# A change to a kernel

A Trainium2 kernel in Tile for eight cores. Each change is traced through the code before it is run; then its result is given, and at the end why.

## The inputs

From the reference program:

~~~python
D_MODEL = 1024
BATCH = 1
SEQ = 256
DEPTH = 2
CTX_LEN = 256
GRID_W = 64
EPS = 1e-6
NEG = -1e30
LB_FLOOR = 1e-30
ML_HEADS = 4
ML_HD = 96
ML_W = ML_HEADS * ML_HD
ML_CHUNK = 64
M_INIT = -1e30
HG_HEADS = 4
HG_DV = 64
HG_DK = 128
HG_W = HG_HEADS * HG_DV
HG_FW = HG_HEADS * HG_DK
HG_CHUNK = 32
DA_HEADS = 4
DA_HD = 48
DA_VD = 2 * DA_HD
DA_W = DA_HEADS * DA_VD
Q_BLOCK = 128
ROPE_BASE = 10000.0
D_MIX = ML_W + HG_W + DA_W
D_FF = ((8 * D_MODEL + 3 * 256 - 1) // (3 * 256)) * 256
IN_SIZES = (ML_W, ML_W, ML_W, ML_W, 2 * ML_HEADS, 2 * ML_HEADS,
            HG_FW, 2 * HG_FW, HG_W, HG_W,
            2 * DA_HEADS * DA_HD, 2 * DA_HEADS * DA_HD, DA_W)
D_IN = sum(IN_SIZES)
kernel_name = 'hybrid_mlstm_hgrn2_diffattn_dit_block'
_drawn_inputs = setup_float32
def setup_float32(seed: int = 0) -> dict:
    key = jax.random.key(0)
    ks = jax.random.split(key, 24)
    f32 = jnp.float32
    L = DEPTH
    D = D_MODEL
    def nrm(k, shape, s):
        return s * jax.random.normal(k, shape, f32)
    return {
        'x': nrm(ks[0], (BATCH, SEQ, D), 1.0),
        'c': nrm(ks[1], (BATCH, D), 1.0),
        'ctx': nrm(ks[2], (BATCH, CTX_LEN, D), 1.0),
        'c_ctx': nrm(ks[3], (D,), 1.0),
        'w_ada': nrm(ks[4], (L, D, 6 * D), 0.5 * D ** -0.5),
        'b_ada': nrm(ks[5], (L, 6 * D), 0.02),
        'g_pre_mix': 1.0 + nrm(ks[6], (L, D), 0.1),
        'g_post_mix': 1.0 + nrm(ks[7], (L, D), 0.1),
        'g_pre_ffn': 1.0 + nrm(ks[8], (L, D), 0.1),
        'g_post_ffn': 1.0 + nrm(ks[9], (L, D), 0.1),
        'w_in': nrm(ks[10], (L, D, D_IN), D ** -0.5),
        'b_in': nrm(ks[11], (L, D_IN), 0.02),
        'w_out': nrm(ks[12], (L, D_MIX, D), D_MIX ** -0.5),
        'ml_f_bias': jnp.linspace(3.0, 6.0, 2 * ML_HEADS, dtype=f32)[None] + nrm(ks[13], (L, 2 * ML_HEADS), 0.1),
        'ml_norm': 1.0 + nrm(ks[14], (L, ML_W), 0.1),
        'hg_lb': nrm(ks[15], (L, 2 * HG_FW), 1.0),
        'hg_norm': 1.0 + nrm(ks[16], (L, HG_W), 0.1),
        'da_lambda': nrm(ks[17], (L, 4, DA_HD), 0.1),
        'da_norm': 1.0 + nrm(ks[18], (L, DA_VD), 0.1),
        'w_ffn_gate': nrm(ks[19], (L, D, D_FF), D ** -0.5),
        'w_ffn_up': nrm(ks[20], (L, D, D_FF), D ** -0.5),
        'w_ffn_down': nrm(ks[21], (L, D_FF, D), D_FF ** -0.5),
    }
def setup_float32(seed=0):
    import zlib
    import numpy as np
    out = dict(_drawn_inputs(seed))
    spreads = {}
    factors = {}
    for name, (base, spread) in spreads.items():
        noise = np.random.default_rng([zlib.crc32(name.encode()), seed]).standard_normal(out[name].shape)
        drawn = base * np.exp(spread * noise) if base else spread * noise
        out[name] = jnp.asarray(drawn.astype(out[name].dtype))
    for name, factor in factors.items():
        out[name] = (out[name] * factor).astype(out[name].dtype)
    return out
def setup_inputs():
    return {k: jnp.asarray(v).astype(jnp.bfloat16) for k, v in setup_float32(0).items()}
~~~

## The kernel

This version passes the check below. Parts that the changes do not touch are left out, as marked.

~~~python
import math
import numpy as np
import ml_dtypes
import concourse.bass as bass
import concourse.tile as tile
from concourse import mybir
from concourse.kernels.custom_comms.mesh import (
    tile_mesh_allgather_device,
    tile_mesh_alltoall_device,
)
BF = mybir.dt.bfloat16
F32 = mybir.dt.float32
I8 = mybir.dt.int8
A = mybir.AluOpType
AF = mybir.ActivationFunctionType
AX = mybir.AxisListType
GROUPS = [list(range(8))]
EPS = 1e-6
NEG = -1e30
EXP_SET = "natural_log_exp_and_others"
SILU_SET = "silu_and_others"
CLAMP = -43.0
LN_S = -57.0 * math.log(2.0)
O_MQ, O_MK, O_MV, O_MO = 0, 384, 768, 1152
O_I, O_F = 1536, 1544
O_HQ, O_HF, O_HI, O_HG = 1552, 2064, 3088, 3344
O_DQ, O_DK, O_DV = 3600, 3984, 4368
LEVELS = (1, 2, 4, 8, 16, 32, 64)
C_MK, C_DK, C_MQ, C_DQ, C_HQ = 0, 96, 192, 288, 384
C_F, C_T, C_OG = 512, 768, 1028
N_WIN = 1188
T_MV, T_G, T_HI, T_DV = 0, 96, 100, 164
def input_shard_spec():
    full = ("core_a", "core_b", "hbm")
    return {
        "w_ada": (None, None, full),
        "b_ada": (None, full),
        "w_ffn_gate": (None, None, full),
        "w_ffn_up": (None, None, full),
        "w_ffn_down": (None, full, None),
    }
# ... lines 42 to 83 left out
def kernel(tc, ins, outs):
    nc = tc.nc
    V, S, G, PE, SP = nc.vector, nc.scalar, nc.gpsimd, nc.tensor, nc.sync
    out = outs[0]
    K = _consts()
# ... lines 89 to 96 left out
    with (
        tc.sbuf_pool(name="pers", bufs=1) as pers,
        tc.sbuf_pool(name="work", bufs=2) as work,
        tc.psum_pool(name="p_att", bufs=3) as p_att,
        tc.psum_pool(name="p_hg", bufs=2) as p_hg,
        tc.psum_pool(name="p_g", bufs=2) as p_g,
        tc.psum_pool(name="p_sm", bufs=1) as p_sm,
    ):
        cnt = [0]
        def T(shape, dt=F32, name=None):
            cnt[0] += 1
            nm = (name or "t") + str(cnt[0])
            return pers.tile(shape, dt, name=nm, tag=nm)
        def W(shape, dt, tag, bufs=None):
            cnt[0] += 1
            kw = {} if bufs is None else {"bufs": bufs}
            return work.tile(shape, dt, name=tag + str(cnt[0]), tag=tag, **kw)
        def PB(pool, shape, dt=F32):
            cnt[0] += 1
            return pool.tile(shape, dt, name="ps" + str(cnt[0]), tag=pool.name)
        turn = [0]
        def PS(shape, dt=F32):
            turn[0] += 1
            return PB((p_att, p_hg, p_g, p_att)[turn[0] % 4], shape, dt)
        def PT(shape, dt=BF):
            return PB(p_sm, shape, dt)
        S.preload_act_table_set(EXP_SET)
        wada = [pers.tile([128, 8, 768], BF, name="wada0", tag="ffn"), None]
# ... lines 125 to 132 left out
        R_ADA = 64
# ... lines 134 to 142 left out
        def warm(lhsT, n, rhs=None):
            ps = PS([128, 512])
            r = ident[:].unsqueeze(1).to_broadcast([128, 4, 128]) if rhs is None else rhs
            for _ in range(n):
                PE.matmul(ps[:, 0:r.free_size()], lhsT=lhsT, rhs=r, start=True, stop=True)
# ... lines 148 to 150 left out
        def win_seg(l, c, n, src):
            SP.dma_start(out=win[l][:, :, c:c + n], in_=ins["w_in"][l].rearrange("(k p) c -> p k c", p=128)[:, :, src])
        SEGS = dict(mv=(C_T + T_MV, 96, O_MV), hi=(C_T + T_HI, 64, O_HI), dv=(C_T + T_DV, 96, O_DV),
                    f0=(C_F, 128, O_HF), f1=(C_F + 128, 128, O_HF + 512), mk=(C_MK, 96, O_MK), mq=(C_MQ, 96, O_MQ), hq=(C_HQ, 128, O_HQ),
                    dk=(C_DK, 96, O_DK), dq=(C_DQ, 96, O_DQ), mo=(C_OG, 96, O_MO), hg=(C_OG + 96, 64, O_HG))
        def load_win(l, names, after=None):
            for nm in names:
                c, n, o = SEGS[nm]
                if after is not None:
                    G.tensor_copy(out=win[l][0:1, 0, c:c + 1], in_=after)
                win_seg(l, c, n, ds(sp_h * n + o, n))
        def load_wif(l):
            SP.dma_start(out=wif[:, l], in_=ins["w_in"][l].rearrange("(k p) c -> p k c", p=128)[:, :, O_I:O_I + 16])
        def win_gates(l):
            d = win[l]
            wv = wif[:, l].rearrange("p k (x q) -> p k x q", x=2)
            V.tensor_copy(out=d[:, :, C_T + T_G:C_T + T_G + 4:2], in_=wv[:, :, :, ds((1 - v_g) * 4 + v_h, 1)].rearrange("p k x q -> p k (x q)"))
            V.tensor_copy(out=d[:, :, C_T + T_G + 1:C_T + T_G + 4:2], in_=wv[:, :, :, ds(v_pid, 1)].rearrange("p k x q -> p k (x q)"))
        WIN_0 = ("mv", "hi")
        WIN_1 = ("dv", "f0", "f1", "mk", "mq", "hq", "dk", "dq", "mo", "hg")
        WIN_A = ("mv", "hi", "dv", "dk", "dq", "mk", "mq", "hq")
        WIN_B = ("mo", "hg", "f0", "f1")
        load_wif(0)
        load_win(0, WIN_0)
        BM, BD, BH, BV, BI, BFB, NB = 0, 384, 672, 1056, 1184, 1200, 1208
# ... lines 176 to 179 left out
        brow_all = pers.tile([1, 2, 4752], BF, name="brow_all", tag="wa")
# ... lines 181 to 183 left out
        def load_wout(l, after=None):
            w = ins["w_out"][l]
            wout.append(pers.tile([128, 4, 2, 1024], BF, name="wout%d" % l, tag="wout"))
# ... lines 187 to 195 left out
        def load_ffn(l, after=None):
            ffn = pers.tile([128, 2 * 8 * 352 + 3 * 1024], BF, name="ffn%d" % l, tag="ffn")
# ... lines 198 to 206 left out
            SP.dma_start(out=wd[l][0:96, 2, :], in_=ins["w_ffn_down"][l, 256:352])
        p_c = PT([128, 16])
        PE.transpose(p_c[:], crow[:], ident[0:16, 0:16])
        cv = T([128, 16], F32, "cv")
# ... lines 211 to 217 left out
        cols = T([128, 76], F32, "cols")
        p_rows = PT([128, 76])
        PE.transpose(p_rows[:], rows[0:76, :], ident[0:76, 0:76])
        V.tensor_copy(out=cols[:], in_=p_rows[:])
# ... lines 222 to 225 left out
        def ada(l, then=None):
            ps = PT([128, 6, 2], F32)
            for j in range(6):
                for k in range(8):
# ... lines 230 to 297 left out
                else:
                    S.activation(out=dst, in_=src, func=AF.Identity,
                                 scale=mod0["a1"][:, k, sec:sec + 1], bias=mod0["s1"][:, k, sec:sec + 1])
        ones_bf = T([128, 128], BF, "ones")
        V.memset(ones_bf[:], 1.0)
        ones_f = T([128, 128], F32, "onesf")
        G.memset(ones_f[:], 1.0)
        ident_f = T([128, 128], F32, "identf")
        G.tensor_copy(out=ident_f[:], in_=ident[:])
        neg_i = T([128, 128], BF, "negi")
        V.tensor_scalar(out=neg_i[:], in0=ident[:], scalar1=-1.0, scalar2=None, op0=A.mult)
        mm = T([128, 2, 128], F32, "mm")
        G.tensor_tensor(out=mm[:], in0=tri[:, 0:2, :], in1=ident_f[:].unsqueeze(1).to_broadcast([128, 2, 128]), op=A.add)
        G.tensor_scalar(out=mm[:], in0=mm[:], scalar1=-1.0, scalar2=-NEG, op0=A.add, op1=A.mult)
        for l in range(2):
            for c, o, x, n in ((BM, 0, 4, 96), (BH, O_HQ, 3, 128), (BV, O_HI, 2, 64), (BD, O_DQ, 3, 96)):
                src = brow_all[:, l, o:o + 4 * x * n].rearrange("a (x h n) -> a x h n", x=x, h=4)
                G.tensor_copy(out=brow[:, l, c:c + x * n].rearrange("a (x n) -> a x n", x=x),
                              in_=src[:, :, ds(g_h, 1), :].rearrange("a x h n -> a x (h n)"))
        G.tensor_copy(out=brow[:, :, BI:BI + 16], in_=brow_all[:, :, O_I:O_I + 16])
        trow = T([1, 2, 260], BF, "trow")
        frow = T([1, 2, 2], BF, "frow")
        orow = T([1, 2, 160], BF, "orow")
        G.tensor_copy(out=trow[:, :, T_MV:T_MV + 96], in_=brow[:, :, BM + 192:BM + 288])
        G.tensor_copy(out=trow[:, :, T_HI:T_HI + 64], in_=brow[:, :, BV:BV + 64])
        G.tensor_copy(out=trow[:, :, T_DV:T_DV + 96], in_=brow[:, :, BD + 192:BD + 288])
        G.tensor_copy(out=orow[:, :, 0:96], in_=brow[:, :, BM + 288:BM + 384])
        G.tensor_copy(out=orow[:, :, 96:160], in_=brow[:, :, BV + 64:BV + 128])
        bi = brow[:, :, BI:BI + 16].rearrange("a l (x q) -> a l x q", x=2)
        fb = brow[:, :, BFB:BFB + 8]
        for d, q in ((0, (1 - g_g) * 4 + g_h), (1, g_pid)):
            G.tensor_copy(out=trow[:, :, T_G + d:T_G + 4:2], in_=bi[:, :, :, ds(q, 1)].rearrange("a l x q -> a l (x q)"))
            G.tensor_copy(out=frow[:, :, d:d + 1], in_=fb[:, :, ds(q, 1)])
        p_b = PS([128, 2, 5])
        V.memset(p_b[:], 0.0)
        for l in range(2):
            for i, (o, n) in enumerate(((BM + 96, 96), (BD + 96, 96), (BM, 96), (BH, 128), (BD, 96))):
                PE.matmul(p_b[0:n, l, i:i + 1], lhsT=brow[:, l, o:o + n], rhs=ones_bf[0:1, 0:1], start=True, stop=True)
        bcols = T([128, 2, 5], F32, "bcols")
        V.tensor_copy(out=bcols[:], in_=p_b[:])
        wada[1] = pers.tile([128, 8, 768], BF, name="wada1", tag="wa")
        SP.dma_start(out=wada[1][:], in_=ins["w_ada"][1].rearrange("(k p) c -> p k c", p=128))
        load_wout(0)
        load_ffn(0)
        gain = T([128, 2, 256], F32, "gain")
        neglam = T([128, 2], F32, "neglam")
        lam_init = [0.8 - 0.6 * math.exp(-0.3 * l) for l in range(2)]
        def small_rows():
            for l in range(2):
                G.dma_start(out=lbrow[0:1, l], in_=ins["hg_lb"][l].rearrange("(d h p) -> h d p", d=2, h=4)[ds(g_h, 1)])
            G.dma_start(out=grow[0:1, :, 0:96], in_=ins["ml_norm"][:, ds(g_h * 96, 96)].unsqueeze(0))
            G.dma_start(out=grow[0:1, :, 96:160], in_=ins["hg_norm"][:, ds(g_h * 64, 64)].unsqueeze(0))
            G.dma_start(out=grow[0:1, :, 160:256], in_=ins["da_norm"][:, :].unsqueeze(0))
            G.dma_start(out=lrow[:], in_=ins["da_lambda"][:, :, :].unsqueeze(0))
            p_gn = PT([128, 512], F32)
            PE.matmul(p_gn[:], lhsT=ones_bf[0:1, :], rhs=grow[:].rearrange("a l c -> a (l c)"), start=True, stop=True)
            V.tensor_copy(out=gain[:].rearrange("p l c -> p (l c)"), in_=p_gn[:])
            lprod = W([1, 2, 2, 48], F32, "ta")
            lv = lrow[:].rearrange("a l (u w) d -> a l u w d", w=2)
            for l in range(2):
                V.tensor_tensor(out=lprod[:, l], in0=lv[:, l, :, 0, :], in1=lv[:, l, :, 1, :], op=A.mult)
            lsum = T([1, 4], F32, "lsum")
            V.reduce_sum(out=lsum[:], in_=lprod[:].rearrange("a l u d -> a (l u) d"), axis=AX.X)
            S.activation(out=lsum[:], in_=lsum[:], func=AF.Exp)
            lam_r = T([1, 2], F32, "lamr")
            V.tensor_tensor(out=lam_r[:], in0=lsum[:, 0:4:2], in1=lsum[:, 1:4:2], op=A.subtract)
            for l in range(2):
                V.tensor_scalar(out=lam_r[:, l:l + 1], in0=lam_r[:, l:l + 1], scalar1=lam_init[l], scalar2=None, op0=A.add)
            p_l = PT([128, 2], F32)
            PE.matmul(p_l[:], lhsT=ones_f[0:1, :], rhs=lam_r[:], start=True, stop=True)
            V.tensor_scalar(out=neglam[:], in0=p_l[:], scalar1=-1.0, scalar2=None, op0=A.mult)
            for l in range(2):
                V.tensor_scalar(out=gain[:, l, 160:256], in0=gain[:, l, 160:256], scalar1=1.0 - lam_init[l], scalar2=None, op0=A.mult)
        neg_row = T([1, 128], BF, "negrow")
        V.memset(neg_row[:], -1.0)
        def lower_bounds():
            p = PT([128, 256], F32)
            PE.matmul(p[:], lhsT=ones_bf[0:1, :], rhs=lbrow[:, 1].rearrange("a d c -> a (d c)"), start=True, stop=False)
            PE.matmul(p[:], lhsT=neg_row[:], rhs=lbrow[:, 0].rearrange("a d c -> a (d c)"), start=False, stop=True)
            o = T([128, 2, 256], F32, "lbo")
            e = W([128, 256], F32, "ta")
            d = W([128, 256], F32, "tb")
            V.tensor_copy(out=d[:], in_=p[:])
            S.activation(out=e[:], in_=d[:], func=AF.Abs)
            S.activation(out=e[:], in_=e[:], func=AF.Exp, scale=-1.0)
            S.activation(out=e[:], in_=e[:], func=AF.Ln, bias=1.0)
            V.scalar_tensor_tensor(out=o[:, 0], in0=d[:], scalar=0.0, in1=e[:], op0=A.min, op1=A.subtract)
            S.activation(out=o[:, 0], in_=o[:, 0], func=AF.Exp)
            V.tensor_scalar(out=o[:, 0], in0=o[:, 0], scalar1=1e-30, scalar2=None, op0=A.max)
            V.scalar_tensor_tensor(out=o[:, 1], in0=d[:], scalar=0.0, in1=e[:], op0=A.max, op1=A.add)
            V.tensor_scalar(out=o[:, 1], in0=o[:, 1], scalar1=-1.0, scalar2=LN_S, op0=A.mult, op1=A.add)
            v = o[:].rearrange("p x (d c) -> p x d c", d=2)
            return v[:, 0], v[:, 1]
        ysends = [T([128, 8, 2, 32], BF, "ysend"), T([128, 8, 2, 32], BF, "ysend")]
        for t in ysends:
            G.memset(t[:], 0.0)
        lbs = {}
        def rstd_cols(dst, src, n):
            S.activation(out=dst, in_=src, func=AF.Ln, scale=1.0 / n, bias=eps_t[:])
            S.activation(out=dst, in_=dst, func=AF.Exp, scale=-0.5)
        xres = T([128, 8, 2, 32], F32, "xres")
        ENG = {mybir.EngineType.PE, mybir.EngineType.DVE, mybir.EngineType.Activation}
        def bsum(sq):
            pss = PB(p_sm, [128, 32])
            for k in range(8):
                PE.matmul(pss[:], lhsT=ones_bf[:], rhs=sq[:, k, :], start=(k == 0), stop=(k == 7))
            return pss
        def bsum_rstd(pss):
            r = W([128, 32], F32, "rstdw", 3)
            S.activation(out=r[:], in_=pss[:], func=AF.Ln, scale=1.0 / 1024, bias=eps_t[:])
            S.activation(out=r[:], in_=r[:], func=AF.Exp, scale=-0.5)
            return r[:].unsqueeze(1).to_broadcast([128, 8, 32])
        def sec(m, i):
            return m[:, :, i].unsqueeze(2).to_broadcast([128, 8, 32])
        def chain(z, gg, a, s, i, dst, n_warm=0):
            pz = PB(p_g, [128, 8, 32])
            z(pz)
            yield
            sq = W([128, 8, 32], BF, "sq", 2)
            S.activation(out=sq[:], in_=pz[:], func=AF.Square)
            zg = W([128, 8, 32], F32, "zg2", 2)
            V.tensor_tensor(out=zg[:], in0=pz[:], in1=sec(gg, i), op=A.mult)
            pss = bsum(sq)
            yield
            r = bsum_rstd(pss)
            V.tensor_tensor(out=zg[:], in0=zg[:], in1=r, op=A.mult)
            V.tensor_tensor(out=xres[:, :, i, :], in0=xres[:, :, i, :], in1=zg[:], op=A.add)
            if a is None:
                return
            yield
            sq = W([128, 8, 32], BF, "sq", 2)
            S.activation(out=sq[:], in_=xres[:, :, i, :], func=AF.Square)
            xg = W([128, 8, 32], F32, "zg2", 2)
            V.tensor_tensor(out=xg[:], in0=xres[:, :, i, :], in1=sec(a, i), op=A.mult)
            pss = bsum(sq)
            if n_warm:
                warm(ident[:], 6, flat3(sq[:]))
            yield
            r = bsum_rstd(pss)
            V.tensor_tensor(out=xg[:], in0=xg[:], in1=r, op=A.mult)
            h = W([128, 8, 32], BF, "h2")
            V.tensor_tensor(out=h[:], in0=xg[:], in1=sec(s, i), op=A.add)
            if n_warm:
                warm(ident[:], max(0, n_warm - 6), flat3(h[:]))
            tile_mesh_allgather_device(tc, flat4(dst[:]), flat3(h[:]), "R p f -> S p R f", replica_groups=GROUPS)
            yield
        def run(*gens):
            for g in gens:
                for _ in g:
                    pass
        flat3 = lambda ap: ap.rearrange("p k t -> p (k t)")
        flat4 = lambda ap: ap.rearrange("p r k t -> p r (k t)")
        halls = {}
        def out_proj(l, i, ymix):
            m = mods[l]
            def z(pz):
                for j in range(8):
                    for x in range(8):
                        PE.matmul(pz[:, j, :], lhsT=wout[l][:, x // 2, x % 2, j * 128:j * 128 + 128], rhs=ymix[:, x // 2, x % 2, :],
                                  start=(x == 0), stop=(x == 7))
            halls[i] = W([128, 8, 8, 32], BF, ("q0", "q3")[i], 1)
            return chain(z, m["gg1"], m["a2"], m["s2"], i, halls[i], 14 if l == 1 else 6 * (1 - i))
        def ffn_steps(l, i):
# ... lines 461 to 466 left out
            def gate_up(f):
                fw = 128 if f < 2 else 96
                pgus[f] = PB(p_att, [128, 2, 256])
                for x, wt in enumerate((wg[l], wu[l])):
                    for k in range(8):
                        PE.matmul(pgus[f][0:fw, x, :], lhsT=wt[:, k, f * 128:f * 128 + fw], rhs=hall[:, :, k, :], start=(k == 0), stop=(k == 7))
# ... lines 473 to 484 left out
            def silu_post(f):
                fw = 128 if f < 2 else 96
                if l == 0:
                    V.tensor_tensor(out=sgs[f], in0=sgs[f], in1=pgus[f][0:fw, 0, :], op=A.mult)
                V.tensor_tensor(out=act[0:fw, f, :], in0=sgs[f], in1=pgus[f][0:fw, 1, :], op=A.mult)
            zs = W([128, 8, 8, 32], BF, ("q1", "q4")[i], 1)
            pds = []
            def down(jj, q, fs):
                j = 2 * jj + q
                for f in fs:
                    fw = 128 if f < 2 else 96
                    PE.matmul(pds[jj][:, q, :], lhsT=wd[l][0:fw, f, j * 128:j * 128 + 128], rhs=act[0:fw, f, :], start=(f == 0), stop=(f == 2))
            def down_start():
                pds.extend(PB(p, [128, 2, 256]) for p in (p_hg, p_hg, p_g, p_att))
                for jj in range(4):
                    down(jj, 0, (0, 1))
# ... lines 501 to 508 left out
            def send():
                zr = zrs[i] = W([128, 8, 8, 32], BF, ("q2", "q5")[i], 1)
                if l == 1:
                    tc.keep_in_program_order(S.preload_act_table_set(EXP_SET))
                    warm(ident[:], 12, zs[:, :, 7, :])
                tile_mesh_alltoall_device(tc, flat4(zr[:]), flat4(zs[:]), replica_groups=GROUPS)
            return gate_up, silu_pre, silu_post, down_start, down_end, send, zs
        def ffn(l, i):
            gu, pre, post, start, end, send, _ = ffn_steps(l, i)
            gu(0), pre(0), gu(1), pre(1), post(0), gu(2), pre(2), post(1), post(2)
            start()
            for jj in range(4):
                end(jj)
            send()
        zrs = {}
        def ffn_out(l, i):
            def z(pz):
                for r in range(8):
                    PE.matmul(flat3(pz[:]), lhsT=ident[:], rhs=flat3(zrs[i][:, r]), start=(r == 0), stop=(r == 7))
            if l == 1:
                return chain(z, mods[l]["gg2"], None, None, i, None)
            halls[i] = W([128, 8, 8, 32], BF, ("q0", "q3")[i], 1)
            return chain(z, mods[l]["gg2"], mods[1]["a1"], mods[1]["s1"], i, halls[i])
        def next_input(i):
            src = halls[i][:].rearrange("p r k c -> p k r c")
            dst = hT0[:].rearrange("p k a (r c) -> p k a r c", c=32)
            for tile, g in ((1 + i, v_g), (3 * i, 1 - v_g)) if i == 1 else ((3 * i, 1 - v_g), (1 + i, v_g)):
                for kh in range(2):
                    kk = slice(4 * kh, 4 * kh + 4)
                    V.tensor_copy(out=dst[:, kk, tile], in_=src[:, kk, ds(g * 4, 4), :])
        def mixers(l, hT, after_projections=None):
# ... lines 540 to 544 left out
            def proj(pool, c, n, mov, nt):
                ps = PB(pool, [128, 512])
                for k in range(8):
                    PE.matmul(ps[0:n, 0:nt], lhsT=w[:, k, c:c + n], rhs=mov(k), start=(k == 0), stop=(k == 7))
                return ps
# ... lines 550 to 564 left out
            def rope_raw(ps, bias, n):
                raw = W([96, 512], BF, "draw")
                S.activation(out=raw[:, 0:n], in_=ps[0:96, 0:n], func=AF.Identity, bias=bias)
                return raw
            def roped(raw, n, m, r0, dst):
                pr = PB(p_hg, [128, 256])
                PE.matmul(pr[0:96, 0:m], lhsT=perm[:], rhs=raw[:, 0:m], start=True, stop=True)
                ta = W([96, 256], F32, "ta")
# ... lines 573 to 578 left out
            def p_t(a):
                ps = PB(p_att, [128, 260])
                for k in range(8):
                    PE.matmul(ps[:], lhsT=hT[:, k, a, :], rhs=w[:, k, C_T:C_T + 260], start=(k == 0), stop=False)
                PE.matmul(ps[:, T_G + 2:T_G + 4], lhsT=ones_bf[0:1, :], rhs=frow[:, l, :], start=False, stop=False)
                PE.matmul(ps[:], lhsT=ones_bf[0:1, :], rhs=trow[:, l, :], start=False, stop=True)
                V.tensor_copy(out=gsel[:, a, :], in_=ps[:, T_G:T_G + 4])
                S.activation(out=tm[:, a, :], in_=ps[:], func=AF.Copy)
            lfh = W([128, 2, 2, 4], BF, "lfh", 1)
            def log_forget():
                fx = gsel[:, :, 2:4]
                lf = W([128, 2, 4], F32, "lf", 1)
                t1 = W([128, 4, 2], F32, "gt1", 1)
                V.scalar_tensor_tensor(out=t1[:], in0=fx, scalar=-1.0, in1=fx, op0=A.mult, op1=A.max)
                S.activation(out=t1[:], in_=t1[:], func=AF.Exp, scale=-1.0)
                S.activation(out=t1[:], in_=t1[:], func=AF.Ln, bias=1.0)
                V.scalar_tensor_tensor(out=lf[:].rearrange("p d a -> p a d"), in0=fx, scalar=0.0, in1=t1[:], op0=A.min, op1=A.subtract)
                V.tensor_copy(out=lfh[:, 0], in_=lf[:])
                V.tensor_tensor(out=lfh[:, 1], in0=lf[:], in1=lfh[:, 0], op=A.subtract)
            def p_f(b):
                ps = PB(p_hg, [128, 2, 256])
                for q in range(2):
                    a = 2 * b + q
                    for k in range(8):
                        PE.matmul(ps[:, q, :], lhsT=hT[:, k, a, :], rhs=w[:, k, C_F:C_F + 256], start=(k == 0), stop=False)
                    PE.matmul(ps[:, q, :], lhsT=ones_bf[0:1, :], rhs=brow[:, l, BH + 128:BH + 384], start=False, stop=True)
                V.tensor_scalar(out=u[:, 2 * b:2 * b + 2].rearrange("p a d c -> p (a d c)"), in0=ps[:].rearrange("p a c -> p (a c)"),
                                scalar1=-80.0, scalar2=None, op0=A.max)
            bown = W([128, 2, 2], F32, "bown", 1)
            dgs = []
            def cum_forget():
                pb = PB(p_sm, [128, 2, 4])
                for x in range(2):
                    la = lfh[:, x, 0, :]
                    mmf(pb[:, 0, :], tri[:, 2, :], la, x == 0, False)
                    mmf(pb[:, 0, 2:3], ones_bf[:], la[:, 3:4], False, False)
                    mmf(pb[:, 0, 0:2], ones_bf[:], la[:, 3:4].to_broadcast([128, 2]), False, False)
                    mmf(pb[:, 0, 0:2], ones_bf[:], la[:, 2:3].to_broadcast([128, 2]), False, False)
                    mmf(pb[:, 0, 1:2], ones_bf[:], la[:, 0:1], False, x == 1)
                for x in range(2):
                    lb_ = lfh[:, x, 1, :]
                    mmf(pb[:, 1, :], tri[:, 3, :], lb_, x == 0, False)
                    mmf(pb[:, 1, 3:4], ones_bf[:], lb_[:, 2:3], False, False)
                    mmf(pb[:, 1, 1:2], ones_bf[:], lb_[:, 2:3], False, False)
                    mmf(pb[:, 1, 1:2], ones_bf[:], lb_[:, 3:4], False, x == 1)
                gg = W([128, 2, 4], F32, "gg", 1)
                V.tensor_tensor(out=gg[:], in0=gsel[:, :, 0:2].rearrange("p a d -> p d a"), in1=pb[:], op=A.subtract)
                V.tensor_copy(out=bown[:, :, 0:ns], in_=pb[:, :, 1:1 + ns])
                for d in range(2):
                    dg = W([128, 4, 128], F32, "pm")
                    V.tensor_tensor(out=dg[:], in0=ident_f[:].unsqueeze(1).to_broadcast([128, 4, 128]),
                                    in1=gg[:, d, :].unsqueeze(2).to_broadcast([128, 4, 128]), op=A.mult)
                    dgs.append(dg)
                    yield
            def p_g2():
                for d in range(2):
                    pg = PB(p_g, [128, 512])
                    PE.matmul(pg[:], lhsT=ones_f[:], rhs=flat(dgs[d][:]), start=True, stop=True)
                    Gm.append(pg)
            half = lambda q: (lambda k: flat(hT[:, k, 2 * q:2 * q + 2, :]))
            raws = {}
            def p_mk(q):
                ps = proj(p_att, C_MK, 96, half(q), 256)
                S.activation(out=mk[:, 256 * q:256 * q + 256], in_=ps[0:96, 0:256], func=AF.Identity, bias=bcol(0))
            def p_mq():
                ps = proj(p_att, C_MQ, 96, mov_own, on)
                V.tensor_scalar(out=flat(mq[:, 0:ns]), in0=ps[0:96, 0:on], scalar1=bcol(2), scalar2=96.0 ** -0.5, op0=A.add, op1=A.mult)
            def p_dk(q):
                ps = proj(p_att, C_DK, 96, half(q), 256)
                if q == 0:
                    raws["k"] = rope_raw(ps, bcol(1), 256)
                else:
                    S.activation(out=dk[:, 256:512], in_=ps[0:96, 0:256], func=AF.Identity, bias=bcol(1))
            def p_hq():
                ps = proj(p_att, C_HQ, 128, mov_own, on)
                S.activation(out=hq, in_=ps[:, 0:on], func=AF.Identity, bias=bcol(3, 128))
            def p_dq():
                ps = proj(p_att, C_DQ, 96, mov_own, on)
                raws["q"] = rope_raw(ps, bcol(4), on)
            def rope_k():
                roped(raws["k"], 256, 256, 0, dk)
            def rope_q():
                roped(raws["q"], on, 128, 128, dq)
            def p_og():
                pog = PB(p_att, [128, 2, 160])
                for i in range(ns):
                    for k in range(8):
                        PE.matmul(pog[:, i, :], lhsT=hT[:, k, 1 + i, :], rhs=w[:, k, C_OG:C_OG + 160], start=(k == 0), stop=False)
                    PE.matmul(pog[:, i, :], lhsT=ones_bf[0:1, :], rhs=orow[:, l, :], start=False, stop=True)
                V.tensor_scalar(out=og[:, 0:ns], in0=pog[:, 0:ns], scalar1=CLAMP, scalar2=None, op0=A.max)
                S.activation(out=gt[:, 0:ns, 96:160], in_=pog[:, 0:ns, 96:160], func=AF.Copy)
            hq = W([128, 256], F32, "hq", 1)[:, 0:on]
            gt_ = {}
            def gates(x):
                if not gt_:
                    gt_["La"], gt_["Lp"] = W([128, 4, 2, 128], F32, "q2", 1), W([128, 4, 2, 128], F32, "q3", 1)
                    LKS = W([128, 2, 2, 4, 2, 128], BF, "zs", 1)
                    gt_["LK"] = LKS[:, 0]
                    gt_["LS"] = LKS[:, 1].rearrange("p x a d c -> p (x a d c)").rearrange("p (d x a c) -> p d x a c", d=2, x=2, a=4)
                sl = slice(2 * x, 2 * x + 2)
                two = lambda t: t[:, sl].rearrange("p a d c -> p (a d c)")
                La, Lp, LK, LS = gt_["La"], gt_["Lp"], gt_["LK"], gt_["LS"]
                S.activation(out=two(E_), in_=two(u), func=AF.Exp, scale=-1.0)
                S.activation(out=two(Lp), in_=two(E_), func=AF.Ln, scale=2.0 ** -57, bias=lns_t[:])
                yield
                if l == 0:
                    V.tensor_scalar(out=two(La), in0=two(E_), scalar1=1e-30, scalar2=None, op0=A.mult)
                    V.scalar_tensor_tensor(out=two(LK[:, 1]), in0=two(u), scalar=-LN_S, in1=two(Lp), op0=A.add, op1=A.add)
                    S.activation(out=two(La), in_=two(La), func=AF.Ln, scale=2.0 ** -57, bias=lns_t[:])
                else:
                    lb, ln1m = lbs["lb"], lbs["ln1m"]
                    V.tensor_tensor(out=La[:, sl], in0=E_[:, sl], in1=lb.unsqueeze(1).to_broadcast([128, 2, 2, 128]), op=A.mult)
                    G.tensor_tensor(out=u[:, sl], in0=u[:, sl], in1=ln1m.unsqueeze(1).to_broadcast([128, 2, 2, 128]), op=A.subtract)
                    S.activation(out=two(La), in_=two(La), func=AF.Ln, scale=2.0 ** -57, bias=lns_t[:])
                    V.tensor_tensor(out=two(LK[:, 1]), in0=two(u), in1=two(Lp), op=A.add)
                yield
                V.tensor_tensor(out=two(LK[:, 0]), in0=two(La), in1=two(Lp), op=A.subtract)
                for d, g in ((0, 1 - v_g), (1, v_g)):
                    V.tensor_copy(out=LS[:, d, :, sl, :], in_=LK[:, :, sl, ds(g, 1), :].rearrange("p x a d c -> p x a (d c)"))
            Xes = {}
            def levels(i):
                a = 1 + i
                LK, LA = gt_["LK"], gt_["LS"][:, 0, 0]
                Xe = Xes[i] = W([128, 16, 128], BF, "Xe")
                for qk in (1, 0):
                    X = [PB(p_hg, [128, 4, 128]) for _ in range(2)]
                    for d in range(2):
                        e = d if qk == 1 else 1 - d
                        for li, b in enumerate(LEVELS):
                            o = X[li // 4][:, li % 4, :].rearrange("p (n e b) -> p n e b", e=2, b=b)[:, :, e, :]
                            has_l = not (qk == 1 and b == 1)
                            if has_l:
                                mmf(o, LK[:, 0, a, d, :], lev[:, d, qk, li, :].rearrange("p (n b) -> p n b", b=b), True, qk == 0)
                            if qk == 1:
                                ni = neg_i[:].rearrange("p (n e b) -> p n e b", e=2, b=b)[:, :, e, :]
                                mmf(o, LK[:, 1, a, d, :], ni, not has_l, True)
                    if qk == 1:
                        mmf(X[1][:, 3, :], LK[:, 1, a, 0, :], neg_i[:], True, True)
                    else:
                        mmf(X[1][:, 3, :], LA[:, a, :], tri[:, 2, :], True, True)
                    for t in range(2):
                        o = 8 * (1 - qk) + 4 * t
                        S.activation(out=Xe[:, o:o + 4], in_=X[t][:], func=AF.Exp)
                    yield
            def half_queries():
                for j in range(2):
                    V.tensor_scalar(out=dqj[:, j, 0:on], in0=dq[:, 0:on], scalar1=hmask[:, j:j + 1], scalar2=None, op0=A.mult)
            def queries():
                hqe = W([128, 256], F32, "ta")[:, 0:on]
                V.tensor_scalar(out=hqe, in0=hq, scalar1=CLAMP, scalar2=None, op0=A.max)
                S.activation(out=hqe, in_=hqe, func=AF.Exp, scale=-1.0)
                S.activation(out=hqe, in_=hqe, func=AF.Ln, bias=1.0)
                S.activation(out=hqe, in_=hqe, func=AF.Exp, scale=-1.0)
                V.tensor_tensor(out=flat(qs[:, 0:ns]), in0=hq, in1=hqe, op=A.mult)
            if l == 0:
                with tc.manual_schedule(engines={mybir.EngineType.PE}):
                    p_t(0), p_t(1), p_t(2), p_t(3), log_forget()
                    p_f(0), p_f(1), run(cum_forget(), gates(0))
                    p_mk(0), p_mk(1), p_g2(), run(gates(1)), p_mq(), p_dk(0), p_dk(1), p_hq(), rope_k(), p_dq(), p_og(), rope_q()
                half_queries()
                queries()
            if l == 0:
                after_projections()
            ocat = W([128, 2, 256], F32, "ocat", 1)
            ss = W([128, 2, 3], F32, "ss", 1)
            PARTS = ((0, 96), (96, 160), (160, 256))
            def out_part(i, x, po):
                lo, hi = PARTS[x]
                jk = W([128, 96], BF, "jk")
                S.activation(out=jk[:, 0:hi - lo], in_=po, func=AF.Square, scale=(hi - lo) ** -0.5, accum_out=ss[:, i, x:x + 1])
                V.tensor_copy(out=ocat[:, i, lo:hi], in_=po)
            def weighted_av(i, x, terms, v0, dv):
                pt = PB(p_att, [128, 4, 128])
                lo = min(t[1] for t in terms)
                for j in range(lo, 4):
                    use = [t for t in terms if t[1] <= j <= t[2]]
                    for n_, (av, _, _, dgm) in enumerate(use):
                        PE.matmul(pt[:, j, :], lhsT=av[:, j * 128:j * 128 + 128], rhs=dgm[:], start=(n_ == 0), stop=(n_ == len(use) - 1))
                aT = W([128, 4, 128], BF, "aT", 3)
                S.activation(out=aT[:, lo:4], in_=pt[:, lo:4], func=AF.Copy)
                yield
                po = PT([128, dv], F32)
                for j in range(lo, 4):
                    PE.matmul(po[:], lhsT=aT[:, j, :], rhs=tm[:, j, v0:v0 + dv], start=(j == lo), stop=(j == 3))
                out_part(i, x, po[:])
            Mx = W([128, 2, 2], F32, "Mx", 1)
            nMx = W([128, 2, 2], F32, "nMx", 1)
            emt = W([128, 2, 2], F32, "emt", 1)
            den = W([128, 2, 2], F32, "den", 1)
            tmpx = W([128, 2], F32, "tmpx", 1)
            dmc = {}
            def row_max():
                if ns == 2:
                    for d in range(2):
                        dmc[d] = W([128, 128], F32, "dmc", 2)
                        V.tensor_tensor_reduce(out=dmc[d][:], in0=Gm[d][:, 256:384], in1=mm[:, d, :], scale=1.0, scalar=-3e38,
                                               op0=A.add, op1=A.max, accum_out=Mx[:, d, 1:2])
                    V.reduce_max(out=tmpx[:, 0:1], in_=Gm[0][:, 384:512], axis=AX.X)
                    V.tensor_tensor(out=Mx[:, 0, 1:2], in0=Mx[:, 0, 1:2], in1=tmpx[:, 0:1], op=A.max)
                for d in range(2):
                    V.tensor_tensor(out=Gm[d][:, 128:256], in0=Gm[d][:, 128:256], in1=mm[:, d, :], op=A.add)
                    V.reduce_max(out=Mx[:, d, 0:1], in_=Gm[d][:, 128 * d:512], axis=AX.X)
                V.tensor_scalar(out=nMx[:, :, 0:ns], in0=Mx[:, :, 0:ns], scalar1=-1.0, scalar2=None, op0=A.mult)
                V.tensor_tensor(out=emt[:, :, 0:ns], in0=nMx[:, :, 0:ns], in1=bown[:, :, 0:ns], op=A.subtract)
                S.activation(out=emt[:, :, 0:ns], in_=emt[:, :, 0:ns], func=AF.Exp)
# ... lines 784 to 786 left out
            def states():
                LK, LS = gt_["LK"], gt_["LS"]
                KA, KB = PB(p_hg, [128, 4, 128]), PB(p_hg, [128, 2, 128])
                LA, NA, LB, NB_ = LS[:, 0, 0], LS[:, 0, 1], LS[:, 1, 0], LS[:, 1, 1]
                mmf(KA[:, 0, :], tri[:, 0, :], LA[:, 0, :], True, False)
                mmf(KA[:, 0, :], neg_i[:], NA[:, 0, :], False, True)
                mmf(KA[:, 1:3, :], tri[:, 0, :], LA[:, 2:4, :], True, False)
                mmf(KA[:, 1:3, :], neg_i[:], NA[:, 2:4, :], False, False)
                mmf(KA[:, 1:3, :], ones_bf[:], LA[:, 0:1, :].to_broadcast([128, 2, 128]), False, False)
                mmf(KA[:, 2, :], ones_bf[:], LA[:, 2, :], False, True)
                na = 3
                if ns == 2:
                    na = 4
                    mmf(KA[:, 3, :], tri[:, 0, :], LA[:, 3, :], True, False)
                    mmf(KA[:, 3, :], neg_i[:], NA[:, 3, :], False, True)
                mmf(KB[:], tri[:, 1, :], LB[:, 2:4, :], True, False)
                mmf(KB[:], neg_i[:], NB_[:, 2:4, :], False, False)
                mmf(KB[:, 0, :], ones_bf[:], LB[:, 3, :], False, True)
                kst = W([128, 6, 128], BF, "kst", 1)
                S.activation(out=kst[:, 0:na], in_=KA[:, 0:na], func=AF.Exp)
                S.activation(out=kst[:, 4:6], in_=KB[:], func=AF.Exp)
                yield
                pst = PB(p_hg, [128, 3, 64])
                for n_, (j, a) in enumerate(((0, 0), (1, 2), (2, 3))):
                    mmf(pst[:, 0, :], kst[:, j, :], vv(a), n_ == 0, n_ == 2)
                for n_, (j, a) in enumerate(((4, 2), (5, 3))):
                    mmf(pst[:, 1, :], kst[:, j, :], vv(a), n_ == 0, n_ == 1)
                if ns == 2:
                    mmf(pst[:, 2, :], kst[:, 3, :], vv(3), True, True)
                V.tensor_copy(out=st[:, 0:ns + 1], in_=pst[:, 0:ns + 1])
                pR = PB(p_hg, [128, 3, 128])
                for i in range(ns):
                    mmf(pR[:, i, :], LK[:, 1, 1 + i, 1, :], neg_i[:], True, True)
                mmf(pR[:, 2, :], LB[:, 1, :], tri[:, 3, :], True, True)
                if ns == 1:
                    S.activation(out=xR[:, 0], in_=pR[:, 0], func=AF.Exp)
                    S.activation(out=xR[:, 2], in_=pR[:, 2], func=AF.Exp)
                else:
                    S.activation(out=xR[:], in_=pR[:], func=AF.Exp)
                V.tensor_tensor(out=xR[:, 2], in0=xR[:, 2], in1=qs[:, 0], op=A.mult)
            def mlstm_out(i):
                pS = PB(p_att, [128, 512])
                k0 = 256 * i
                PE.matmul(pS[:, k0:512], lhsT=mq[:, i, :], rhs=mk[:, k0:512], start=True, stop=True)
                terms = []
                for d in range(2):
                    dd = W([128, 512], BF, "dd", 3)
                    if i == 0:
                        lo, hi = 128 * d, 512
                        S.activation(out=dd[:, lo:hi], in_=Gm[d][:, lo:hi], func=AF.Exp, bias=nMx[:, d, i:i + 1])
                    else:
                        lo, hi = 256, 512 - 128 * d
                        S.activation(out=dd[:, 256:384], in_=dmc[d][:], func=AF.Exp, bias=nMx[:, d, i:i + 1])
                        if d == 0:
                            S.activation(out=dd[:, 384:512], in_=Gm[d][:, 384:512], func=AF.Exp, bias=nMx[:, d, i:i + 1])
                    av = W([128, 512], BF, "av", 4)
                    V.tensor_tensor_reduce(out=av[:, lo:hi], in0=pS[:, lo:hi], in1=dd[:, lo:hi], scale=1.0, scalar=0.0,
                                           op0=A.mult, op1=A.add, accum_out=den[:, d, i:i + 1])
                    dgm = W([128, 128], BF, "dgm", 4)
                    terms.append((av, lo // 128, hi // 128 - 1, dgm))
                V.tensor_tensor(out=emt[:, :, i], in0=den[:, :, i], in1=emt[:, :, i], op=A.max)
                V.scalar_tensor_tensor(out=den[:, :, i], in0=den[:, :, i], scalar=-1.0, in1=emt[:, :, i], op0=A.mult, op1=A.max)
                V.reciprocal(out=den[:, :, i], in_=den[:, :, i])
                for d in range(2):
                    V.tensor_scalar(out=terms[d][3][:], in0=ident[:], scalar1=den[:, d, i:i + 1], scalar2=None, op0=A.mult)
                yield
                yield from weighted_av(i, 0, terms, T_MV, 96)
            def diff_out(i):
                k0 = 256 * i
                mx = W([128, 2], F32, "dmx")
                zs = W([128, 2], F32, "dzs")
                rz = W([128, 2], F32, "drz")
                terms = []
                for j in range(2):
                    pS = PB(p_att, [128, 512])
                    PE.matmul(pS[:, k0:512], lhsT=dqj[:, j, i * 128:i * 128 + 128], rhs=dk[:, k0:512], start=True, stop=True)
                    V.reduce_max(out=mx[:, j:j + 1], in_=pS[:, k0:512], axis=AX.X, negate=True)
                    e = W([128, 512], BF, "de", 4)
                    S.activation(out=e[:, k0:512], in_=pS[:, k0:512], func=AF.Exp, bias=mx[:, j:j + 1], accum_out=zs[:, j:j + 1])
                    dgm = W([128, 128], BF, "dgm", 4)
                    terms.append((e, k0 // 128, 3, dgm))
                yield
                V.reciprocal(out=rz[:], in_=zs[:])
                V.tensor_scalar(out=terms[0][3][:], in0=ident[:], scalar1=rz[:, 0:1], scalar2=None, op0=A.mult)
                V.tensor_scalar(out=terms[1][3][:], in0=ident[:], scalar1=rz[:, 1:2], scalar2=neglam[:, l:l + 1], op0=A.mult, op1=A.mult)
                yield from weighted_av(i, 2, terms, T_DV, 96)
            def hgrn_out(i):
                a, Xe = 1 + i, Xes[i]
                V.tensor_tensor(out=Xe[:, 8:16], in0=Xe[:, 8:16], in1=qs[:, i].unsqueeze(1).to_broadcast([128, 8, 128]), op=A.mult)
                pm = W([128, 8, 128], BF, "pm")
                for hf in range(2):
                    P = PB(p_hg, [128, 4, 128])
                    for t in range(4):
                        li = 4 * hf + t
                        if li < 7:
                            mmf(P[:, t, :], Xe[:, li, :], Xe[:, 8 + li, :], True, True)
                        else:
                            mmf(P[:, t, :], Xe[:, 7, :], qs[:, i], True, False)
                            mmf(P[:, t, :], xR[:, i], qs[:, i], False, True)
                    V.tensor_tensor(out=pm[:, 4 * hf:4 * hf + 4], in0=P[:], in1=masks[:, 4 * hf:4 * hf + 4], op=A.mult)
                yield
                po = PT([128, 64], F32)
                for li in range(8):
                    mmf(po[:], pm[:, li, :], vv(a), li == 0, False)
                if i == 0:
                    mmf(po[:], Xe[:, 15, :], st[:, 0, :], False, False)
                    mmf(po[:], xR[:, 2], st[:, 1, :], False, True)
                else:
                    mmf(po[:], Xe[:, 15, :], st[:, 2, :], False, True)
                out_part(i, 1, po[:])
            rs = W([128, 2, 3], F32, "rs", 1)
            yb = W([128, 2, 256], BF, "yb", 1)
            def finish(i):
                rstd_cols(rs[:, i], ss[:, i], 1.0)
                for x, (lo, hi) in enumerate(PARTS):
                    gsrc = og[:, i, lo:hi] if x < 2 else gain[:, l, lo:hi]
                    V.scalar_tensor_tensor(out=yb[:, i, lo:hi], in0=ocat[:, i, lo:hi], scalar=rs[:, i, x:x + 1], in1=gsrc, op0=A.mult, op1=A.mult)
                pt = PB(p_att, [128, 2, 128], BF)
                for f in range(2):
                    PE.transpose(pt[:, f, :], yb[:, i, f * 128:f * 128 + 128], ident[:])
                ysend = ysends[(l + i) % 2]
                V.tensor_copy(out=ysend[:, ds(v_g * 4, 4), :, :].rearrange("p r f t -> p f r t"),
                              in_=pt[:].rearrange("p f (r t) -> p f r t", t=32))
                yrecv = W([128, 8, 2, 32], BF, "yrecv")
                if l == 1:
                    warm(ident[:], 3, ysend[:].rearrange("p r f t -> p (r f t)"))
                tile_mesh_alltoall_device(tc, yrecv[:].rearrange("p r f t -> p r (f t)"), ysend[:].rearrange("p r f t -> p r (f t)"),
                                          replica_groups=GROUPS)
                ymix = W([128, 4, 2, 32], BF, "ymix")
                G.tensor_copy(out=ymix[:].rearrange("p r f t -> p r (f t)"), in_=yrecv[:, ds(g_g * 4, 4)].rearrange("p r f t -> p r (f t)"))
                if l == 0 and i == 0:
                    load_win(1, WIN_A, yrecv[0:1, 0, 0, 0:1])
                return ymix
            def out_gates():
                E2 = V if l == 0 else G
                o_ = og[:, 0:ns]
                S.activation(out=o_, in_=o_, func=AF.Exp, scale=-1.0)
                S.activation(out=o_, in_=o_, func=AF.Ln, bias=1.0)
                S.activation(out=o_, in_=o_, func=AF.Exp, scale=-1.0)
                E2.tensor_tensor(out=o_, in0=o_, in1=gain[:, l, 0:160].unsqueeze(1).to_broadcast([128, ns, 160]), op=A.mult)
                E2.tensor_tensor(out=og[:, 0:ns, 96:160], in0=og[:, 0:ns, 96:160], in1=gt[:, 0:ns, 96:160], op=A.mult)
            if l == 1:
                with tc.manual_schedule(engines=ENG):
                    lbs["lb"], lbs["ln1m"] = lower_bounds()
                    p_t(0), p_t(1), next_input(1), p_f(0), run(gates(0)), p_t(2), p_t(3), log_forget(), p_f(1)
                    after_projections()
                    gate1, cum, lev1, sta = gates(1), cum_forget(), levels(0), states()
                    ml, diff, hgrn = mlstm_out(0), diff_out(0), hgrn_out(0)
                    next(gate1), next(cum), next(gate1), run(cum, gate1)
                    p_hq(), p_og(), p_mq(), next(lev1), p_mk(0), p_g2()
                    out_gates(), queries(), run(lev1), row_max()
                    p_mk(1), next(sta), p_dk(0), p_dq(), next(ml)
                    rope_k(), rope_q(), half_queries(), run(sta), p_dk(1)
                    next(diff), next(hgrn), next(ml), next(diff), run(hgrn, ml, diff)
                    y_lat = finish(0)
                return run(out_proj(1, 0, y_lat))
            row_max()
            run(states())
            out_gates()
            run(mlstm_out(0), levels(0), hgrn_out(0), diff_out(0))
            y_lat = finish(0)
            run(mlstm_out(1), levels(1), hgrn_out(1))
            lat = out_proj(0, 0, y_lat)
            with tc.manual_schedule(engines=ENG):
                diff = diff_out(1)
                next(diff), next(lat), next(diff), next(lat), next(lat)
                run(diff)
                y_ctx = finish(1)
                run(lat)
                return y_ctx
        ENG = {mybir.EngineType.PE, mybir.EngineType.DVE, mybir.EngineType.Activation}
        mods = [mod0, None]
        def prepare_next():
            p_x = PT([128, 8, 64])
            for k in range(8):
                PE.transpose(p_x[:, k, :], xown[:, k * 128:(k + 1) * 128], ident[0:64, 0:64])
            V.tensor_copy(out=xres[:].rearrange("p k s i -> p (k s i)"), in_=p_x[:].rearrange("p k t -> p (k t)"))
            small_rows()
            mods[1] = ada(1)
            win[1] = pers.tile([128, 8, N_WIN], BF, name="win1", tag="wa")
            win_gates(1)
        def next_weights():
            load_wout(1, hT0[0:1, 0, 2, 0:1])
            load_ffn(1, hT0[0:1, 0, 2, 0:1])
        y_ctx = mixers(0, hT0, prepare_next)
        with tc.manual_schedule(engines=ENG):
            ctx = out_proj(0, 1, y_ctx)
            gu, pre, post, start, end, send, _ = ffn_steps(0, 0)
            next(ctx), next(ctx)
            gu(0), next(ctx), next(ctx), gu(1), next(ctx)
            load_win(1, WIN_B, halls[0][0:1, 0, 0, 0:1])
            pre(0), gu(2), pre(1), post(0)
            gu_c, pre_c, post_c, start_c, end_c, send_c, zr_c = ffn_steps(0, 1)
            pre(2), post(1), gu_c(0), post(2), start(), pre_c(0)
            end(0), end(1), end(2), end(3), send()
            lat = ffn_out(0, 0)
            gu_c(1), post_c(0), pre_c(1), gu_c(2), post_c(1), pre_c(2), next(lat), next(lat)
            post_c(2), start_c(), next(lat), end_c(0), end_c(1), next(lat), end_c(2), end_c(3), send_c(), next(lat)
            warm(ident[:], 12, zr_c[:, :, 7, :])
            ctx = ffn_out(0, 1)
            next(ctx), next(ctx)
            warm(ident[:], 8, zr_c[:, :, 7, :])
            next(ctx), next(ctx)
            next_input(0)
            next(ctx)
        mixers(1, hT0, next_weights)
        ffn(1, 0)
        run(ffn_out(1, 0))
        xb = W([128, 8, 32], BF, "ta")
        V.tensor_copy(out=xb[:], in_=xres[:, :, 0, :])
        po = PT([128, 2, 128])
        for q in range(4):
            for j in range(2):
                PE.transpose(po[32 * q:32 * q + 32, j, :], xb[:, 2 * q + j, :], ident[:])
        xo = W([128, 256], BF, "tb")
        V.tensor_copy(out=xo[:], in_=po[:].rearrange("p j c -> p (j c)"))
        xall = W([128, 8, 256], BF, "q0", 1)
        tile_mesh_allgather_device(tc, xall[:], xo[:], "R p f -> S p R f", replica_groups=GROUPS)
        ov = out[0].rearrange("(r i) (q f) -> q i r f", i=32, q=4)
        for q in range(4):
            (SP if q % 2 == 0 else S).dma_start(out=ov[q], in_=xall[32 * q:32 * q + 32])
~~~

## The check

Each version is built for the chip and then run in the instruction-level simulator with its race detector on. The run must end, and the outputs must be finite and agree with the reference within bounds. A version can fail by a data race, a semaphore race, a deadlock, NaN or inf, wrong values, a read of memory that it has not written, or a refusal by the build. The simulator fills memory that was never written with NaN and refuses most reads of bytes that still belong to an earlier tile. Tile gives a tile its slot at its first write; tiles of one tag take their slots in the order in which the code first writes them, while other ready work may be reordered; a deadlock over slots is found when the kernel is built.

## Change 1, to the kernel above

~~~diff
--- before.py
+++ after.py
@@ -690,8 +690,9 @@
                     V.tensor_tensor(out=La[:, sl], in0=E_[:, sl], in1=lb.unsqueeze(1).to_broadcast([128, 2, 2, 128]), op=A.mult)
                     G.tensor_tensor(out=u[:, sl], in0=u[:, sl], in1=ln1m.unsqueeze(1).to_broadcast([128, 2, 2, 128]), op=A.subtract)
                     S.activation(out=two(La), in_=two(La), func=AF.Ln, scale=2.0 ** -57, bias=lns_t[:])
+                yield
+                if l == 1:
                     V.tensor_tensor(out=two(LK[:, 1]), in0=two(u), in1=two(Lp), op=A.add)
-                yield
                 V.tensor_tensor(out=two(LK[:, 0]), in0=two(La), in1=two(Lp), op=A.subtract)
                 for d, g in ((0, 1 - v_g), (1, v_g)):
                     V.tensor_copy(out=LS[:, d, :, sl, :], in_=LK[:, :, sl, ds(g, 1), :].rearrange("p x a d c -> p x a (d c)"))
@@ -927,17 +928,17 @@
                 E2.tensor_tensor(out=og[:, 0:ns, 96:160], in0=og[:, 0:ns, 96:160], in1=gt[:, 0:ns, 96:160], op=A.mult)
             if l == 1:
                 with tc.manual_schedule(engines=ENG):
-                    lbs["lb"], lbs["ln1m"] = lower_bounds()
                     p_t(0), p_t(1), next_input(1), p_f(0), run(gates(0)), p_t(2), p_t(3), log_forget(), p_f(1)
                     after_projections()
                     gate1, cum, lev1, sta = gates(1), cum_forget(), levels(0), states()
                     ml, diff, hgrn = mlstm_out(0), diff_out(0), hgrn_out(0)
-                    next(gate1), next(cum), next(gate1), run(cum, gate1)
-                    p_hq(), p_og(), p_mq(), next(lev1), p_mk(0), p_g2()
-                    out_gates(), queries(), run(lev1), row_max()
-                    p_mk(1), next(sta), p_dk(0), p_dq(), next(ml)
-                    rope_k(), rope_q(), half_queries(), run(sta), p_dk(1)
-                    next(diff), next(hgrn), next(ml), next(diff), run(hgrn, ml, diff)
+                    next(gate1), next(cum), next(gate1)
+                    p_hq(), p_og(), p_mq(), run(cum, gate1)
+                    p_dk(0), p_dq(), rope_k(), rope_q(), half_queries()
+                    next(lev1), p_mk(0), p_g2(), p_mk(1)
+                    queries(), out_gates(), run(lev1), row_max()
+                    p_dk(1), next(sta), next(diff), next(ml), run(sta)
+                    next(hgrn), next(diff), next(ml), run(hgrn, ml, diff)
                     y_lat = finish(0)
                 return run(out_proj(1, 0, y_lat))
             row_max()
@@ -981,7 +982,9 @@
             end(0), end(1), end(2), end(3), send()
             lat = ffn_out(0, 0)
             gu_c(1), post_c(0), pre_c(1), gu_c(2), post_c(1), pre_c(2), next(lat), next(lat)
-            post_c(2), start_c(), next(lat), end_c(0), end_c(1), next(lat), end_c(2), end_c(3), send_c(), next(lat)
+            post_c(2), start_c(), next(lat), end_c(0), end_c(1), next(lat), end_c(2), end_c(3), send_c()
+            lbs["lb"], lbs["ln1m"] = lower_bounds()
+            next(lat)
             warm(ident[:], 12, zr_c[:, :, 7, :])
             ctx = ffn_out(0, 1)
             next(ctx), next(ctx)
~~~

### Trace

1. The diff, hunk by hunk.
 - `gates`: the second `yield` moves above the layer-1 add into `LK[:, 1]`, which gets its own `if l == 1:`. Buffers: `u`, `Lp`, `LK`.
 - Layer-1 block of `mixers`: `lower_bounds()` is removed from its head. The calls of `gate1`, `cum`, `p_dk`, `p_dq`, the ropes, `lev1`, `sta`, `diff`, `ml` and `hgrn` are reordered. Tags: `p_att` (3 slots), `p_hg` (2), `p_g` (2), `p_sm` (1), `draw`, `ta`, `pm`, `dgm`.
 - Layer-0 FFN block: `lower_bounds()` is inserted after `send_c()` and before the fifth `next(lat)`. Tags: `p_sm`, `ta`, `tb`, and the persistent `lbo`.

2. `gates`, yield count. Before: one yield after `Lp`, one after the `LK[:, 1]` add, so two. After: one after `Lp`, one before the add, so still two. For `l == 0`, `LK[:, 1]` is still written by the `scalar_tensor_tensor` ahead of the second yield. For `l == 1`, the add still precedes `V.tensor_copy(out=LS...)`, which reads both `x` planes. `u` is altered on GpSimd and then read by Vector; Tile places that semaphore from the tracked accesses. All readers still follow their writers.

3. Layer-1 reorder, projections. Is `raws["k"]` present when `rope_k()` runs? `p_dk(0)` and `p_dq()` stand directly before the ropes, and `draw` has two slots for the two raws. `half_queries()` reads `dq` after `rope_q()`. `p_dk(1)` writes `dk[:, 256:512]` before `next(diff)` multiplies by `dk[:, 0:512]`. `p_mk(0)` and `p_mk(1)` precede `next(ml)`. These reads all have earlier writers.

4. Layer-1 reorder, generators. `next(gate1), next(cum), next(gate1)` leaves `gate1` at its second yield, and `run(cum, gate1)` finishes it before `next(lev1)` and `next(sta)` read `LK` and `LS`. `cum` reads `pb` completely before its first yield, so `p_sm` is free across the projections. `dgs` holds two `pm` tiles in two slots. `p_g2()` reads both before the `pm` tile of `hgrn` is written. `row_max()` follows `p_g2()`, and `emt` and `nMx` are ready for `next(ml)`.

5. Layer-1 reorder, PSUM slots. `next(sta)` takes `KA` and `KB` from the two `p_hg` slots, and both are read by Exp before its yield. `next(diff)` and `next(ml)` take three `p_att` tiles, each with its readers inside the same step. `weighted_av` reads `pt` into `aT` before it yields, and takes its `PT` tile only after the yield, with `out_part` as reader straight after. `hgrn` behaves the same way with `po`. Four `dgm` tiles fit four slots whichever of `diff` and `ml` writes first. Nothing stalls here.

6. `lower_bounds` at its new place, inputs. `lbrow` is filled by `small_rows()`, which `prepare_next` calls during `mixers(0, ...)`, earlier in the code. `neg_row`, `ones_bf` and the function itself are defined before. The allocation line of `lbrow` is left out, but it is read earlier than before, not later. `lbo` is persistent under a unique name, so the views in `lbs` stay good until the layer-1 `gates`. The instructions are legal: matmuls into a [128, 256] F32 PSUM tile, which is 1024 bytes of a 2 KiB bank, and Vector and Scalar operations in SBUF after one copy from PSUM.

7. `lower_bounds`, its PSUM slot. `p = PT([128, 256], F32)` goes to `PB(p_sm, ...)` with tag `pool.name`, and `p_sm` has `bufs=1`. Who holds that single slot at the call? `bsum` also does `pss = PB(p_sm, [128, 32])`, so the state of `lat` decides.

8. Count of the steps of `lat = ffn_out(0, 0)`, whose `a` is `mods[1]["a1"]` and not None.
 - Call 1: `z(pz)`, yield.
 - Call 2: `sq`, `zg`, first `pss = bsum(sq)`, yield.
 - Call 3: `bsum_rstd(pss)`, update of `xres`, yield.
 - Call 4: second `sq`, `xg`, second `pss = bsum(sq)`, yield (`n_warm` is 0).
 - Call 5: `r = bsum_rstd(pss)`, `h`, allgather, yield.
 The line with `pre_c(2)` makes calls 1 and 2. The line with `start_c()` makes call 3 after `start_c()` and call 4 after `end_c(1)`. Then come `end_c(2), end_c(3), send_c()`, the new `lower_bounds()`, and call 5.

9. So at the inserted line the second `pss` has been written by eight matmuls but its one reader, the `AF.Ln` of `bsum_rstd`, stands in call 5, after `lower_bounds()`. A release depends on all accessors of a tile, so the slot is not free until that Ln has run.

10. Can the Ln run ahead of the inserted code? The block is `tc.manual_schedule(engines=ENG)`, and `ENG` holds PE, DVE and Activation, so these three follow program order. On Activation the order is: `S.activation(out=e[:], in_=d[:], func=AF.Abs)`, further lower-bound activations, and only then the Ln of `pss`. Abs needs `d`. `d` comes from `V.tensor_copy(out=d[:], in_=p[:])`, which needs the two matmuls into `p`. The first matmul is the first write of `p` and needs the `p_sm` slot, which needs the Ln. The Trainium skill's PSUM page also has the ScalarE queue as strict FIFO, so the engine itself cannot step past Abs.

11. Does a second slot or an early reader open the cycle? `p_sm` has one slot. The pools hold 3 + 2 + 2 + 1 = 8 slots, one for each of the eight 2 KiB banks, and `PB` names the pool explicitly, so nothing falls over to another one. `bsum_rstd` is the only reader of `pss`. The ring closes: matmul `p`, copy `d`, Abs, Ln of `pss`, slot of `p`. At its old place `lower_bounds()` stood at the head of the layer-1 block, after the previous chains had consumed their `pss`.

12. Remaining: `e` and `d` on `ta` and `tb`. Earlier `ta` tiles, from `lprod`, `roped` and `queries`, have finished readers by then, so these tags add no wait. `ffn_steps`, `silu_pre` and `down_end` are partly left out, but the ring needs none of their lines.

13. Weighing: steps 2 to 6 leave no fault in the reordered layer-1 block. The ring in step 10 is fixed by program order on every schedule, so it is not a matter of timing. The forecast is a deadlock over the single `p_sm` slot, expected while the kernel is built, before any value is computed.

Verdict before the run: it deadlocks (chance of passing: 3 in 100).

### Result

The version deadlocked.

~~~text
concourse.bass_interp.DeadlockException: Deadlock detected!
Tile ps280_1716 (needed by I-1717, InstMatmult from kernel.py::375) is waiting for a slot of tag 'p_sm' of pool 'p_sm' (bufs=1); all of that tag's slots are held by ps278_1690.
If the tiles on a line above must be live at the same time, raise bufs= for their tag or give some of them another tag.
Core 0, ins I-1718, InstMatmult from kernel.py::376 deadlocked waiting for instruction I-1717, InstMatmult from kernel.py::375 to start in instruction I-1718
Core 0, ins I-1722, InstTensorCopy from kernel.py::380 deadlocked waiting for instruction I-1718, InstMatmult from kernel.py::376 to complete in instruction I-1722
Core 0, ins I-1723, InstActivation from kernel.py::381 deadlocked waiting for instruction I-1722, InstTensorCopy from kernel.py::380 to complete in instruction I-1723
Core 0, ins I-1724, InstActivation from kernel.py::382 deadlocked waiting for instruction I-1723, InstActivation from kernel.py::381 to complete in instruction I-1724
Core 0, ins I-1725, InstActivation from kernel.py::383 deadlocked waiting for instruction I-1724, InstActivation from kernel.py::382 to complete in instruction I-1725
Core 0, ins I-1726, InstTensorScalarPtr from kernel.py::384 deadlocked waiting for instruction I-1725, InstActivation from kernel.py::383 to complete in instruction I-1726
Core 0, ins I-1726, InstTensorScalarPtr from kernel.py::384 deadlocked waiting for instruction I-1722, InstTensorCopy from kernel.py::380 to complete in instruction I-1726
Core 0, ins I-1727, InstActivation from kernel.py::385 deadlocked waiting for instruction I-1726, InstTensorScalarPtr from kernel.py::384 to complete in instruction I-1727
Core 0, ins I-1727, InstActivation from kernel.py::385 deadlocked waiting for instruction I-1725, InstActivation from kernel.py::383 to start in instruction I-1727
Core 0, ins I-1728, InstTensorScalarPtr from kernels/tile_own_e1754cc8
~~~

## Trying a fix

Steps 7 to 11 found this: `ps280_1716`, needed by matmul I-1717, is `p` of `lower_bounds()`; `ps278_1690` is the second `pss` of `lat`, still without its Ln. The repair can place that reader first. Moving the new call behind the fifth `next(lat)` does so before `ctx` takes `p_sm`.

~~~diff
--- before.py
+++ after.py
@@ -984,6 +984,6 @@
             gu_c(1), post_c(0), pre_c(1), gu_c(2), post_c(1), pre_c(2), next(lat), next(lat)
             post_c(2), start_c(), next(lat), end_c(0), end_c(1), next(lat), end_c(2), end_c(3), send_c()
+            next(lat)
             lbs["lb"], lbs["ln1m"] = lower_bounds()
-            next(lat)
             warm(ident[:], 12, zr_c[:, :, 7, :])
             ctx = ffn_out(0, 1)
~~~

Call 5 now issues the Ln that frees `pss` before `p` is written, and the Vector copy out of `p` stands before the first `bsum` of `ctx`, so both handovers run forward. No tile or byte is added. The risk left is a fault in the reordered layer-1 block that the deadlock hid: `p_hg`, `p_att`, `pm` and `dgm` were recounted without a conflict, but lines of `silu_pre` and the allocation of `lbrow` are not printed. Chance of passing: 88 in 100.

The patched version passed the check.

The run confirms that the ring is gone and that the reordered layer-1 block, kept whole, passes with it; neither the move nor that block was tested alone, and the patched version was not run on a chip. The patch cures the fault. It gives up the call's place ahead of the fifth step of `lat`. A call before the fourth `next(lat)` would also find `pss` read, though no run tried that.

## Why change 1 failed

A tile keeps its slot until all its accessors have run, and `manual_schedule` keeps PE, DVE and Activation in code order. The last reader of the old tile in `p_sm`, declared with `bufs=1`, must therefore not stand behind an instruction that waits for the new tile. Here the Ln of `pss` stands behind Abs on Activation, and Abs waits through `d` for `p`. In the passing kernel the call stood at the head of the layer-1 block, after `ctx` had taken its five steps and every `pss` had been read.

On a chip. The build stops while the instructions are being ordered, so no program exists and nothing reaches a chip.

The trace in hindsight. Step 12 is wrong in one detail: it calls `silu_pre` and `down_end` partly left out, but no line of either definition is printed. Steps 8 to 10 decided it, and the message confirms them. The patched version keeps the reordered layer-1 block and the call in the layer-0 FFN block, one step of `lat` later, so the doubts closed in steps 2 to 6 are settled as far as the simulator shows.

To carry over. When a helper that takes a single-slot PSUM tag is moved between two steps of a generator under `tc.manual_schedule`, count the steps to see whether a tile of that tag is still unread, and whether its reader stands, in the order of its own engine or through what it needs, behind an instruction that waits for the helper's tile.
